# A change to a kernel

A Trainium2 kernel in raw Bass. Each change is traced through the code before it is run; then its result is given, and at the end why.

## The inputs

From the reference program:

~~~python
D_MODEL = 2048
BATCH = 1
SEQ = 256
DEPTH = 1
MIX_WIDTH = D_MODEL
RWKV_WIDTH = MIX_WIDTH // 2
RWKV_HEAD = 64
RWKV_HEADS = RWKV_WIDTH // RWKV_HEAD
DECAY_LORA = 64
AAA_LORA = 64
GATE_LORA = 160
RWKV_LN_EPS = 64e-5
ATT_WIDTH = MIX_WIDTH - RWKV_WIDTH
ATT_HEAD = 128
ATT_HEADS = ATT_WIDTH // ATT_HEAD
ATT_KV_HEADS = 2
IDX_HEADS = 16
IDX_HEAD = 64
TOPK_MAX = 256
Q_BLOCK = 128
ROPE_THETA = 500000.0
N_MEM = 256
CROSS_HEADS = 4
CROSS_HEAD = 128
D_FF = 4 * D_MODEL
NORM_EPS = 1e-5
RWKV_SPLITS = (RWKV_WIDTH, RWKV_WIDTH, RWKV_WIDTH, DECAY_LORA, AAA_LORA, GATE_LORA)
ATT_SPLITS = (ATT_WIDTH, ATT_KV_HEADS * ATT_HEAD, ATT_KV_HEADS * ATT_HEAD,
              IDX_HEADS * IDX_HEAD, IDX_HEAD, IDX_HEADS)
RWKV_COLS = sum(RWKV_SPLITS)
ATT_COLS = sum(ATT_SPLITS)
IN_COLS = RWKV_COLS + ATT_COLS
GRID_W = 64
CTX_LEN = 256
N_MIXERS = 3
N_MOD = 6
EPS = 1e-6
NEG_INF = -1e30
D_FF_2 = 5632
FFN_CONV = 3
CHUNK = 128
A_WIDTH = 2 * D_MODEL
A_GROUPS = 16
NA_HEADS = 16
def setup_inputs(seed=0):
    out = dict(first_inputs(seed))
    for name, value in second_inputs(seed + 1).items():
        if name != "x":
            out[name + "_2"] = value
    return out
def setup_inputs(seed=0):
    import zlib
    import numpy as np
    out = dict(_drawn_inputs(seed))
    spreads = {}
    factors = {'a0': 3.11,
     'k_k': 3.615,
     'lnx_w': 5.928,
     'lnx_b': 6.297,
     'norm_cross': 8.0,
     'norm_mem': 8.0,
     'norm_mlp': 7.546,
     'ffn_conv_b_2': 5.219}
    for name, (base, spread) in spreads.items():
        noise = np.random.default_rng([zlib.crc32(name.encode()), seed]).standard_normal(out[name].shape)
        drawn = base * np.exp(spread * noise) if base else spread * noise
        out[name] = jnp.asarray(drawn.astype(out[name].dtype))
    for name, factor in factors.items():
        out[name] = (out[name] * factor).astype(out[name].dtype)
    return out
~~~

## The kernel

This version passes the check below. Parts that the changes do not touch are left out, as marked.

~~~python
from contextlib import ExitStack
import numpy as np
import concourse.bass as bass
from concourse import mybir
F32 = mybir.dt.float32
F32R = mybir.dt.float32r
I32 = mybir.dt.int32
U8 = mybir.dt.uint8
ALU = mybir.AluOpType
ACT = mybir.ActivationFunctionType
AX_X = mybir.AxisListType.X
P = 128
# ... lines 13 to 29 left out
ADA_MLP = 128
# ... lines 31 to 41 left out
NPAR = _n
# ... lines 43 to 58 left out
def make_mixers(nc, at, sem, A, K, e):
    proj, par, col, one, ps, ident, act_in = (e[x] for x in "proj par col one ps ident act_in".split())
# ... lines 61 to 80 left out
    def temps(name, shape, early, early_stride, late, late_stride):
        first, rest = lane(name + "_", shape, early, early_stride), lane(name, shape, late, late_stride)
# ... lines 83 to 182 left out
    def gpsimd(pool):
# ... lines 184 to 201 left out
        evacuated = lambda n: pool.wait_ge(e["evac_done"], 8 + 4 * n)
# ... lines 203 to 270 left out
    def gate_a(act, i):
        for g in lanes:
            PT.wait(act, g, i, "g")
            PA.done(act.activation(gg[2 * (i % 2) + g][:, :], bank(i, g, "g")[:, T:2 * T], ACT.Copy), g, "gg")
# ... lines 275 to 297 left out
    def turned_a(act, i):
        for g in lanes:
            PT.wait(act, g, i, "tr")
            PA.done(act.activation(aw[i][g][:, :, :, 0:CH], by_head(bank(i, g, "tr")[:, 0:T]), ACT.Copy), g, "ta")
            PA.done(act.activation(tm[i][g][:, 0, :, :], bank(i, g, "tr")[:, T:2 * T].rearrange("p (a b) -> p a b", a=2),
                                   ACT.Copy), g, "tb")
            PA.done(act.activation(tm[i][g][:, 1:3, :, :], bank(i, g, "tv").rearrange("p (a b c) -> p a b c", a=2, b=2),
                                   ACT.Copy), g, "tc")
    def scalar(act):
        act.wait_ge(pre_d, 2)
        act.dma_start(lwa1[:, :, :, :], A["lora"][2:8].rearrange("n p b c -> p n b c")).then_inc(lw_in, 16)
        def unit(i):
            for g in lanes:
                CA.done(act.activation(xx[g][:, :, :, :].rearrange("p a b c -> p (a b) c"),
                                       i64.unsqueeze(1).to_broadcast([P, 8, CH]), ACT.Copy), g, "ey")
        def applied_v(i):
            for g in lanes:
                CT.wait(act, g, i, "w")
                CA.done(act.activation(aw[i][g][:, :, :, CH:P], ps[:, 4 * g + 2, 0:T].rearrange("p (h b f) -> p h b f", h=2, b=2),
                                       ACT.Copy), g, "zw")
        def product(i, lv):
            for g in lanes:
                CT.wait(act, g, i, f"p{lv}")
                CA.done(act.activation(pp[g][:, :, :], ps[:, 4 * g, 0:T].rearrange("p (a b) -> p a b", a=4), ACT.Copy),
                        g, f"c{lv}")
        def applied(i):
            for g in lanes:
                CT.wait(act, g, i, "au")
                CA.done(act.activation(pa[g][:, :, :, :], ps[:, 4 * g, :].rearrange("p (a b c) -> p a b c", a=2, b=2),
                                       ACT.Copy), g, "ac")
            for g in lanes:
                CD.wait(act, g, i, "r2")
                CA.done(act.activation(swap(y1[g][:, :]), ps[:, 4 * g + 1:4 * g + 3, P:T].rearrange("p c (b t) -> p c b t", b=2),
                                       ACT.Copy), g, "y1")
# ... lines 332 to 338 left out
        def high(i):
            for g in lanes:
                for z in lanes:
                    YD.wait(act, z, i, "yg")
                YA.done(act.activation(act_in[:, 2 * i + g, 0:T], yq[g][:, :], ACT.Copy), g, "hi")
# ... lines 344 to 390 left out
        for k in range(9):
            if k < 4:
                exponentials(k + 4)
            if k < 8:
# ... lines 395 to 397 left out
                HA.done(act.activation(pt[k % 2][:, :, :], ps[:, 4 * (k % 2) + 1, 0:384].rearrange("p (a b) -> p a b", a=3),
                                       ACT.Copy), 0, f"pc{k}")
            if k >= 1:
                q = k - 1
                HT.wait(act, 0, 0, f"o{q}")
                HA.done(act.activation(act_in[:, 8 + q, 0:T], ps[:, 4 * (q % 2), 0:T], ACT.Copy), 0, f"h{q}")
    def index_scalar(act, n):
# ... lines 405 to 434 left out
        if n == 62:
            IT.wait(act, 0, 0, "vt")
            IA.done(act.activation(proj[:, T_VA:T_VA + 2, 1:TW], ps[:, 1, :].rearrange("p (a b) -> p a b", a=2), ACT.Copy),
# ... lines 438 to 442 left out
        def d(name, ins, chain=False):
# ... lines 444 to 520 left out
        def jd(name, ins, chain=False):
# ... lines 522 to 539 left out
    def index_tensor(pe, g, s):
# ... lines 541 to 548 left out
        evacuated = lambda n: pe.wait_ge(e["evac_done"], 8 + 4 * n)
        if (g, s) == (3, 2):
            evacuated(3)
            for b in range(2):
                ins = pe.transpose(ps[:, 3, b * P:(b + 1) * P], proj[:, T_KI, 1 + b * P:1 + (b + 1) * P], ident[:, :])
# ... lines 554 to 584 left out
        if (g, s) == (7, 2):
            evacuated(7)
            for v in range(2):
                for b in range(2):
                    ins = pe.transpose(ps[:, 1, (2 * v + b) * P:(2 * v + b + 1) * P],
                                       proj[:, T_VA + v, 1 + b * P:1 + (b + 1) * P], ident[:, :])
# ... lines 591 to 616 left out
    def pd(dve, i, g, name, ins, chain=False):
# ... lines 618 to 675 left out
        def cd(i, g, name, ins, chain=False):
# ... lines 677 to 723 left out
        def yd_(i, g, name, ins, chain=False):
# ... lines 725 to 757 left out
        def hd_(name, ins, chain=False):
# ... lines 759 to 853 left out
    def spread(pe, out, x):
        for b in range(2):
            for hd in range(2):
                ins = pe.matmul(out[rows(hd), b * P:(b + 1) * P], x[:, 2 * b + hd:2 * b + hd + 1].to_broadcast([P, CH]), ident[:, :],
# ... lines 858 to 871 left out
    def turn_t(pe, i, which=lanes):
        for g in which:
# ... lines 874 to 878 left out
            for w, x in enumerate((ar[q], bk[q])):
                for b in range(2):
                    pe.transpose(bank(i, g, "tr")[:, (2 * w + b) * P:(2 * w + b + 1) * P], x[:, 0, b * P:(b + 1) * P],
                                 ident[:, :])
            for b in range(2):
                pe.transpose(bank(i, g, "tv")[:, b * P:(b + 1) * P], bk[q][:, 1, b * P:(b + 1) * P], ident[:, :])
                ins = pe.transpose(bank(i, g, "tv")[:, T + b * P:T + (b + 1) * P],
                                   tiles(2 * i + g)[2][:, b * P:(b + 1) * P], ident[:, :])
            PT.done(ins, g, "tr")
    def tensor(pe):
# ... lines 889 to 891 left out
        def chunk_products(i):
            for g in lanes:
# ... lines 894 to 897 left out
                if i == 0 and g:
                    pe.wait_ge(e["evac_done"], e["p_done"])
# ... lines 900 to 1035 left out
        def turned_p(k):
# ... lines 1037 to 1041 left out
            for b in range(3):
                ins = pe.transpose(ps[:, 4 * (k % 2) + 1, b * P:(b + 1) * P], sm[k][:, b * P:(b + 1) * P], ident[:, :])
# ... lines 1044 to 1161 left out
class Lin:
    def __init__(self, n0, g0, lens, iters):
        self.n0, self.g0, self.lens, self.iters, self.S = n0, g0, lens, iters, sum(lens)
        self.ends = [sum(lens[:k + 1]) for k in range(len(lens))]
        assert n0 % RING == 0 and self.S % RING == 0 and (iters == 1 or len(lens) % 2 == 0)
    def slot(self, i, p):
        return self.n0 + i * self.S + p
    def group(self, i, g):
        return self.g0 + i * len(self.lens) + g
    def tile(self, i, g, t):
        return 4 * self.group(i, g) + t
    def bank(self, g, t):
        return 4 * ((self.g0 + g) % 2) + t
def build(nc, A, out):
    ctx = ExitStack()
    def sem(name):
        return ctx.enter_context(nc.semaphore(name))
    def sems(names):
        return [sem(x) for x in names.split()]
    base = (nc.sbuf_base + 31) // 32 * 32
    room = nc.sbuf_usable_end - base - 32
    nc.alloc_sbuf_tensor("arena", [P, room], U8)
    K = 1024
    def at(name, shape, off, dt=F32, end=None):
        size = 4
        for d in shape[1:]:
            size *= d
        assert off + size <= (room if end is None else end), (name, off, size)
        return nc.alloc_sbuf_tensor_at(name, shape, dt, offset=base + off)
    O_RAW, O_HI, O_LO, O_XN, O_ACT, O_P = 16 * K, 32 * K, 48 * K, 64 * K, 96 * K, 128 * K
    O_KV = O_P + (NT * TW * 4 + 31) // 32 * 32
    O_ADA = O_KV + 8 * K
    O_PAR = O_ADA + 8 * K
    O_TMP = O_PAR + (NPAR * 4 + 31) // 32 * 32
    h = at("h", [P, DC, T], 0)
    raw = at("raw", [P, RING, SLOT], O_RAW)
    whi = at("whi", [P, RING, SLOT], O_HI, F32R)
    wlo = at("wlo", [P, RING, SLOT], O_LO, F32R)
    xn = at("xn", [P, DC, 2 * T], O_XN, F32R)
    act_in = at("act_in", [P, DC, 2 * T], O_ACT, F32R)
    proj = at("proj", [P, NT, TW], O_P)
    kv = at("kv", [P, 8, T], O_KV)
    adaw = at("adaw", [P, 2, SLOT], O_ADA)
    par = at("par", [P, NPAR], O_PAR)
    hl = at("hl", [P, 4, T], O_TMP)
    tt = at("tt", [P, 4, T], O_TMP + 4 * K)
    ss = at("ss", [P, T], O_TMP + 8 * K)
    rstd = at("rstd", [P, T], O_TMP + 9 * K)
    ident = at("ident", [P, P], O_TMP + 10 * K)
    ones = at("ones", [P, P], O_TMP + 10 * K + 512)
# ... lines 1212 to 1218 stand in the diff
    ssm = at("ssm", [P, T], O_P + 4 * K)
    nx = at("nx", [P, 2, T], O_P + 5 * K)
    qx = at("qx", [P, 4, T], O_P + 32 * K)
    vx = at("vx", [P, 4, 2, P], O_P + 36 * K)
    sx = at("sx", [P, 4, 2, T], O_P + 8 * K)
    pxt = at("pxt", [P, 2, 4, P], O_P + 44 * K)
    stx = at("stx", [P, 4, 4], O_PAR + 4 * (COL["spare"]))
    tg = at("tg", [P, 4, T], O_P + 32 * K)
    sg = at("sg", [P, T], O_P + 36 * K)
    adaq = at("adaq", [P, 2, SLOT], O_KV)
    adb = at("adb", [P, 8, 512], O_P + 32 * K)
    ada_land = [adaw[:, 0, :], adaw[:, 1, :], adaq[:, 0, :], adaq[:, 1, :]]
    vtk = at("vtk", [P, AWC // 2, 2, T], O_P)
    vmix = at("vmix", [P, AWC, T], O_P)
    wst = at("wst", [P, 16, P], O_ACT + 24 * K)
    wsr = [at("wsr0", [P, 16, P], O_KV), at("wsr1", [P, 16, P], O_ADA)]
    bsb = at("bsb", [P, 16, P], O_P + 40 * K, end=O_KV)
    ssq = at("ssq", [P, 2, 8], O_TMP + 11 * K + 736)
    scr = at("scr", [P, 16], O_TMP + 11 * K + 800)
    nfg = at("nfg", [P, DC], O_TMP + 11 * K + 928)
    nt = at("nt", [P, 8, 2], O_TMP + 11 * K + 864)
    avs = at("avs", [P, 8, 2], O_PAR + 4 * (COL["spare"]))
    zc = at("zc", [P, 4, T + 2], O_P)
    yc = at("yc", [P, 4, T], O_P + 8 * K)
    fin = at("fin", [P, DC, T], O_P + 16 * K)
    ps = ctx.enter_context(nc.psum_tensor("ps", [P, 8, 512], F32))
    def col(name, j=0, n=1):
        c = COL[name] + j
        return par[:, bass.ds(c, n)] if not isinstance(c, int) else par[:, c:c + n]
    def one(x):
        return x.rearrange("p a c -> p (a c)")
    L, n, g = {}, 0, 0
    for name, it, lens in [("w_in", 6, [8, 8]), ("mix_out", 1, [8] * 4), ("kv", 1, [8, 8]), ("q", 1, [8]),
                           ("o", 1, [2] * 4), ("mlp", 4, [8] * 8), ("a_v", 4, [8, 8]), ("a_uo", 2, [8] * 8),
                           ("ffn", 2, [8] * 12), ("ffn_tail", 1, [8] * 6 + [6] * 4)]:
        L[name] = Lin(n, g, lens, it)
        n += it * sum(lens)
        g += it * len(lens)
    NSLOT = n
    MEM_AT, CROSS_AT = 14, 9
    AHEAD = {"mix_out": "kv", "kv": "q", "q": "o", "o": "mlp", "mlp": "a_v", "a_v": "a_uo", "a_uo": "ffn",
             "ffn": "ffn_tail"}
    FED = ("w_in", "mlp", "a_v", "ffn")
    primed = lambda nm: 2 * RING if nm in FED else RING if nm in AHEAD.values() else 0
    LATE = ("q", "o", "mlp", "a_uo")
    TAIL_FIRST = ("q", "o", "mlp", "a_uo")
# ... lines 1265 to 1267 left out
    hi_done, lo_done, slot_used, tile_done, hl_done, evac_done = sems(
        "hi_done lo_done slot_used tile_done hl_done evac_done")
    ada_sum, ada_red, row_done, mod_done = sems("ada_sum ada_red row_done mod_done")
# ... lines 1271 to 1275 left out
    cols_zero, silu_done, h_normed, fin_done = sems("cols_zero silu_done h_normed fin_done")
# ... lines 1277 to 1280 left out
    NORM = {nm: k for k, nm in enumerate(["mix", "mem", "cross", "mlp", "final", "g0", "g1", "out"])}
    SQ, k = {}, 0
    for nm, c in [("mix", 16), ("mem", 16), ("cross", 16), ("mlp", 16), ("final", 32), ("g1", 16),
# ... lines 1284 to 1286 left out
    XP = {nm: 16 * k for k, nm in enumerate(["mix", "mem", "cross", "mlp", "g0", "g1"])}
    HS = {"mix_out": (0, "cross"), "o": (16, "mlp"), "mlp": (32, "final"), "a_uo": (96, "g1"),
          "ffn": (128, "out"), "ffn_tail": (160, "out")}
    SQ_AT = {"mix_out": SQ["cross"][0], "o": SQ["mlp"][0], "mlp": SQ["final"][0], "a_uo": SQ["g1"][0],
             "ffn": SQ["out"][0], "ffn_tail": SQ["out"][0]}
    stat_bank = {nm: L[ph].bank(0, 0) for nm, ph in [("mix", "w_in"),
                                                     ("mlp", "mlp"), ("final", "a_v"), ("g0", "a_v"),
                                                     ("g1", "ffn")]}
    stat_bank["mem"], stat_bank["cross"] = L["mix_out"].bank(0, 1), L["kv"].bank(1, 0)
    stat_bank["out"] = L["ffn_tail"].bank(10, 0)
    SPREADS = ["mix", "mlp", "g0", "g1", "out"]
    spread_bank = {nm: 4 - 4 * (stat_bank[nm] // 4) + 1 for nm in SPREADS}
    RS = {}
    def sums_h(nm, i):
        return nm != "ffn" and isinstance(i, int) and i == L[nm].iters - 1
    AI = {"mlp": 0, "a_uo": 64, "ffn": 96, "ffn_tail": 128}
# ... lines 1303 to 1309 left out
    mixer = make_mixers(nc, at, sem, A, K, dict(O_HI=O_HI, O_ACT=O_ACT, O_KV=O_KV, proj=proj, par=par,
                                                col=col, one=one, ps=ps, ident=ident, act_in=act_in,
                                                evac_done=evac_done, apart=apart, preload=preload, memx=memx, mem_in=mem_in, par_in=par_in,
                                                O_HL=O_TMP, O_RAW=O_RAW, O_ADA=O_ADA, xn_ready=xn_ready, sh_done=sh_done,
                                                p_done=8 + 4 * 12))
    norm_after = {"mlp": L["mlp"].g0, "final": L["a_v"].g0,
                  "g0": L["a_v"].g0, "g1": L["ffn"].g0, "out": L["ffn_tail"].g0 + 10}
    red_bank = {"g0": stat_bank["final"] + 1, "g1": stat_bank["g1"] + 1}
    FT = {"ffn": 0, "ffn_tail": 64}
    FC = {"ffn": 0, "ffn_tail": 32}
# ... lines 1320 to 1328 left out
    def cross_scalar(act, split):
        split(0, 0)
        preload(act, ACT.Exp)
        for k in range(6):
# ... lines 1333 to 1337 left out
            if 1 <= k <= 4:
# ... lines 1339 to 1342 left out
                XA.done(act.activation(pxt[:, q % 2, :, :], ps[:, 4 + q % 2, :].rearrange("p (a b) -> p a b", a=4),
                                       ACT.Copy), 0, f"pc{q}")
            if k == 4:
                split(0, 1)
            if k >= 2:
                q = k - 2
                XT.wait(act, 0, 0, f"o{q}")
                XA.done(act.activation(act_in[:, q, 0:T], ps[:, 6 + q % 2, 0:T], ACT.Copy), 0, f"h{q}")
# ... lines 1351 to 1380 left out
    def cross_tensor(pe):
# ... lines 1382 to 1385 left out
        def turned(k):
# ... lines 1387 to 1389 left out
            for b in range(2):
                for m in range(2):
                    ins = pe.transpose(ps[:, 4 + k % 2, (2 * m + b) * P:(2 * m + b + 1) * P], sx[:, k, b, m * P:(m + 1) * P],
                                       ident[:, :])
# ... lines 1394 to 1410 left out
    def rstd_scalar(act):
# ... lines 1412 to 1416 left out
        for k in range(4):
            w = slice(4 * k, 4 * k + 4)
            act.activation(wsr[0][:, w, :], wst[:, w, :], ACT.Copy, scale=avs[:, 3, 0:1]).then_inc(w_scaled, 1)
# ... lines 1420 to 1447 left out
    def mixing(pe, g, s):
# ... lines 1449 to 1455 left out
        pe.wait_ge(evac_done, 8 + 4 * (uo.g0 + g))
# ... lines 1457 to 1464 left out
    def _(sp):
        for q in range(4):
            sp.dma_start(h[:, 4 * q:4 * q + 4, :], A["xT"][:, 4 * q:4 * q + 4, :]).then_inc(x_in[q], 16)
        def load(n, r):
            sp.wait_ge(lo_done, n + 1)
            sp.dma_start(raw[:, r, :], A["stream"][bass.ds(n, 1), :, :].rearrange("a p c -> (a p) c"))\
              .then_inc(w_landed[r], 16)
        def load_ada(m, r):
            sp.wait_ge(ada_sum, 2 * m + 1)
            sp.dma_start(ada_land[r], A["ada"][bass.ds(m, 1), :, :].rearrange("a p c -> (a p) c"))\
              .then_inc(ada_landed[r], 16)
        def stream(n0, n1):
            with sp.Fori(0, (n1 - n0) // 4) as q:
                for r in range(4):
                    load(n0 + 4 * q + r, r)
        first = L["mix_out"].n0
        stream(0, first)
        mixer["sync"](sp)
        for r in range(RING):
            load(first + r, r)
        sp.wait_ge(mixer["lo"], mixer["lo_all"])
        def stream_with_ada(n0, m0, count):
            with sp.Fori(0, (count - 4) // 4) as q:
                for r in range(8):
                    if r % 2 == 0:
                        load_ada(m0 + 4 * q + r // 2, r // 2)
                    load(n0 + 4 + 8 * q + r, r % 4)
            for r in range(4):
                load_ada(m0 + count - 4 + r, r)
                load(n0 + 2 * count - 4 + r, r)
        mlp, a_v, uo = L["mlp"], L["a_v"], L["a_uo"]
        stream(first + 4, mlp.n0 + 4)
        stream_with_ada(mlp.n0, 0, ADA_MLP)
        stream(a_v.n0, a_v.n0 + 4)
        stream_with_ada(a_v.n0, ADA_MLP, ADA_V)
        stream(uo.n0, uo.n0 + 68)
        sp.wait_ge(mixed, 16)
        stream_with_ada(uo.n0 + 64, ADA_MLP + ADA_V, ADA_V)
        stream(L["ffn"].n0, NSLOT)
        for q in range(4):
            sp.wait_ge(fin_done, 4 * q + 4)
            sp.dma_start(out[:, 4 * q:4 * q + 4, :], fin[:, 4 * q:4 * q + 4, :]).then_inc(out_in, 16)
        sp.wait_ge(out_in, 64)
    @block.gpsimd
    def _(pool):
# ... lines 1510 to 1518 stand in the diff
                pool.wait_ge(stat_done, 1 if nm == "cross" else NORM[nm])
            if nm == "mem":
                pool.wait_ge(stat_done, 1)
                pool.sem_inc(ss_done, 1)
            for m in range(*SQ[nm]) if part is None else part:
                q, two = m - n0, nm == "final"
                pool.wait_ge(sq_done, m + 1)
                if m:
                    pool.wait_ge(ss_done, m)
                acc, new, first = (ssm, sqm[:, q % 4, :], q == 0) if nm == "mem" else (ss, tt[:, q % 4, :], q == 0)
                if two:
                    acc, new, first = (sg, tg[:, q // 2 % 4, :], q == 1) if q % 2 else (ss, tt[:, q // 2 % 4, :], q == 0)
                if first:
                    pool.tensor_copy(acc[:, :], new).then_inc(ss_done, 1)
                else:
                    pool.tensor_tensor(acc[:, :], acc[:, :], new, ALU.add).then_inc(ss_done, 1)
        mixer["gpsimd"](pool)
        sum_squares("mem")
        sum_squares("cross")
        for nm in ("mlp", "final", "g1", "out"):
            sum_squares(nm)
    @block.scalar
    def _(act):
        act.dma_start(par[:, :], A["par"]).then_inc(par_in, 16)
        act.dma_start(ident[:, :], A["const"][:, C_ID, :]).then_inc(const_in, 16)
        mixer["loads"](act)
        loop = looped(act)
        def split(lin):
            def f(i, p):
                r = p % RING
                act.wait_ge(w_landed[r], 16 * (lin.n0 // 4 + i * (lin.S // 4) + p // 4 + 1))
                act.wait_ge(slot_used, lin.slot(i, p) + 1)
                act.activation(whi[:, r, :], raw[:, r, :], ACT.Copy).then_inc(hi_done, 1)
            return f
        def half(lin, i, g, t):
            tile_wait(act, lin, i, g, t)
            act.wait_ge(evac_done, lin.tile(i, g, t) + 5)
            act.activation(hl[:, t, :], ps[:, lin.bank(g, t), T:2 * T], ACT.Copy).then_inc(hl_done, 1)
        def squares(src, dst, n0, chunks=range(DC)):
            for j in chunks:
                if j >= 4:
                    act.wait_ge(ss_done, n0 + j - 3)
                act.activation(dst[:, j % 4, :], src[:, j, :], ACT.Square).then_inc(sq_done, 1)
        def norm(nm):
            y, x = (nx[:, 1, :], nx[:, 0, :]) if nm in ("mem", "cross") else (nt[:, 1, :], nt[:, 0, :])
            act.wait_ge(rt_done, NORM[nm] + 1)
            act.activation(y, x, ACT.Sqrt, scale=-2.0).then_inc(rs_done, 1)
        def prepare(nm, shift=None, chunks=range(DC), ahead=None):
# ... lines 1567 to 1573 left out
        def residual(nm, i, down):
            def f(g):
                def q(t):
# ... lines 1577 to 1581 left out
                    if nm == "mlp":
# ... lines 1583 to 1587 left out
        def high(nm, i, m):
            act.wait_ge(r_done, AI[nm] + 16 * i + m + 1)
            act.activation(act_in[:, m, 0:T], tt[:, m % 4, :], ACT.Copy).then_inc(ah_done, 1)
        def run(nm, evac, aside=None):
            lin = L[nm]
            schedule(unrolled if nm in ("w_in", "a_v", "a_uo") else loop, lin.iters, lin.lens, split(lin), lambda i, g, t: evac(lin, i, g, t),
                     primed(nm), split(L[AHEAD[nm]]) if nm in AHEAD and nm not in LATE else None, aside, nm in TAIL_FIRST)
        act.wait_ge(cols_zero, 2)
# ... lines 1596 to 1605 left out
        def w_in(lin, i, g, t):
            def before(t):
                j = 8 * i + 4 * g + t
                if j in MIXED:
# ... lines 1610 to 1612 left out
                    act.wait_ge(evac_done, lin.tile(i, g, t) + 9)
# ... lines 1614 to 1618 left out
            if n == 20:
                mixer["lora_act"](act)
            if n == 60:
                mixer["late_loads"](act)
            mixer["index_scalar"](act, n)
        run("w_in", w_in, index)
        mixer["scalar"](act)
        act.wait_ge(mixer["lo"], mixer["lo_all"])
        def mem_norm(i, p):
            if p < 9:
                squares(memx, sqm, SQ["mem"][0], range(4 * (p - 5), 4 * (p - 4)))
            if p == MEM_AT:
                norm("mem")
            if MEM_AT + 1 < p <= MEM_AT + 1 + DC:
                prepare("mem", None, [p - MEM_AT - 2])
        act.wait_ge(mem_in, 16)
        run("mix_out", lambda lin, i, g, t: staged(t, lambda t: half(lin, i, g, t), residual("mix_out", i, 0)(g)),
            mem_norm)
        def cross_norm(i, p):
            if p == CROSS_AT:
                norm("cross")
            if CROSS_AT + 1 < p <= CROSS_AT + 1 + DC // 2:
                prepare("cross", None, range(2 * (p - CROSS_AT - 2), 2 * (p - CROSS_AT - 1)))
        def values(lin, b):
            if b > 1:
                return
            if b == 0:
                act.wait_ge(tile_done, 3 * lin.group(0, 1) + 3)
            else:
                act.wait_ge(slot_used, lin.slot(0, lin.ends[1]) + RING)
            act.activation(vx[:, :, b, :], ps[:, lin.bank(1, 2 * b), :].rearrange("p (a c) -> p a c", a=4), ACT.Copy)\
               .then_inc(evac_done, 2)
            act.sem_inc(hl_done, 2)
        run("kv", lambda lin, i, g, t: half(lin, i, g, t) if g == 0 else values(lin, t), cross_norm)
        run("q", half)
        cross_scalar(act, split(L["o"]))
        run("o", lambda lin, i, g, t: staged(t, lambda t: half(lin, i, g, t), residual("o", i, 0)(g)))
        split(L["mlp"])(0, 0)
        norm("mlp")
        split(L["mlp"])(0, 1)
        prepare("mlp", ahead=split(L["mlp"]))
        def mlp(lin, i, g, t):
            if g < 4:
                staged(t, lambda t: half(lin, i, g, t), lambda t: high("mlp", i, 4 * g + t))
            else:
                staged(t, lambda t: half(lin, i, g, t), residual("mlp", i, 4)(g))
# ... lines 1665 to 1671 stand in the diff
        rows("g0", ada, 16)
        split(L["a_v"])(0, 1)
        act.wait_ge(mod_done, 1)
        act.dma_start(wst[:, :, :], A["wsT"]).then_inc(mix_in, 16)
        act.dma_start(bsb[:, :, :], A["bsb"]).then_inc(mix_in, 16)
        prepare("g0", 0, ahead=split(L["a_v"]))
        def a_v(lin, i, g, b):
            if b > 1:
                return
            o = 2 * i + g
            if b == 0:
                act.wait_ge(tile_done, 3 * lin.group(i, g) + 3)
            else:
                act.wait_ge(slot_used, lin.slot(i, lin.ends[g]) + RING)
            v = vtk[:, 2 * o:2 * o + 2, b, :]
            act.activation(v, ps[:, lin.bank(g, 2 * b), :].rearrange("p (a c) -> p a c", a=2), ACT.Gelu_apprx_tanh)\
               .then_inc(evac_done, 2)
            act.wait_ge(evac_done, lin.tile(i, g, 2 * b + 1) + 9)
            act.activation(tt[:, 2 * b:2 * b + 2, :], v, ACT.Square, accum_out=ssq[:, b, o:o + 1]).then_inc(v_done, 1)
        run("a_v", a_v)
        act.sem_inc(hl_done, 32)
        rstd_scalar(act)
        def a_uo(lin, i, g, t):
            def gelu(t):
                act.wait_ge(evac_done, lin.tile(i, g, t) + 9)
                act.activation(tt[:, t, :], tt[:, t, :], ACT.Gelu_apprx_tanh).then_inc(g_done, 1)
            if g < 4:
                staged(t, lambda t: half(lin, i, g, t), gelu, lambda t: high("a_uo", i, 4 * g + t))
            else:
                staged(t, lambda t: half(lin, i, g, t), residual("a_uo", i, 4)(g))
        run("a_uo", a_uo)
        split(L["ffn"])(0, 0)
        norm("g1")
        rows("g1", adb, 8)
        split(L["ffn"])(0, 1)
        prepare("g1", 48, ahead=split(L["ffn"]))
        def ffn(nm, up):
            def f(lin, i, g, t):
                if g >= up:
                    return staged(t, lambda t: half(lin, i, g, t), residual(nm, i, up)(g))
                k4 = FT[nm] + 4 * (len(lin.lens) - 4) * i + 4 * g
                def middle(t):
                    act.wait_ge(evac_done, lin.tile(i, g, t) + 9)
                    apart(act)
                    a = FC[nm] + 16 * i + 2 * g + t % 2
                    c = COL["conv"] + 8 * a + 4 * (t // 2)
# ... lines 1718 to 1729 left out
        run("ffn", ffn("ffn", 8))
        run("ffn_tail", ffn("ffn_tail", 6))
        norm("out")
    @block.vector
    def _(dve):
        dve.sem_inc(lo_done, RING)
        dve.sem_inc(evac_done, 8)
        dve.sem_inc(ada_sum, 7)
# ... lines 1738 to 1747 left out
        def sum_ada(sums, n0, per=32):
            def f(i, p):
# ... lines 1750 to 1754 left out
                for c in range(2):
                    dst = sums[:, a, :] if isinstance(a, int) else one(sums[:, bass.ds(a, 1), :])
# ... lines 1757 to 1760 left out
                    else:
                        dve.wait_ge(ada_sum, 2 * n + c + 7)
                        ins = dve.scalar_tensor_tensor(dst, w, s, dst, ALU.mult, ALU.add)
                    ins.then_inc(ada_sum, 1)
            return f
        def add(lin, i, g, t, dst):
            dve.wait_ge(hl_done, lin.tile(i, g, t) + 1)
            dve.tensor_tensor(dst, ps[:, lin.bank(g, t), 0:T], hl[:, t, :], ALU.add).then_inc(evac_done, 1)
        def norm(nm, eps, width=D):
            dve.wait_ge(stat_done, NORM[nm] + (2 if nm == "final" else 1))
            b = stat_bank[nm]
            if nm in norm_after:
                dve.wait_ge(evac_done, 8 + 4 * norm_after[nm])
            wide = nm in ("mem", "cross")
            half_x, root, y, sq = ((nx[:, 0, :], nx[:, 1, :], rstd[:, :], nx[:, 1, :]) if wide else
                                   (nt[:, 0, :], nt[:, 1, :], nt[:, 4 if nm == "final" else 2, :], nt[:, 3, :]))
# ... lines 1777 to 1780 left out
            if nm == "g0":
# ... lines 1782 to 1794 left out
            if nm == "g0":
# ... lines 1796 to 1799 left out
        def prepare(nm, src, gain, shift=None, chunks=range(DC), ahead=None):
# ... lines 1801 to 1806 left out
            for j in chunks:
# ... lines 1808 to 1810 left out
                if nm == "g0" and j == 4:
# ... lines 1812 to 1823 left out
        def residual(nm, i, down, gate=None):
            def f(g):
                def q(t):
# ... lines 1827 to 1829 left out
                    elif nm == "mlp":
# ... lines 1831 to 1834 left out
                    dve.wait_ge(evac_done, L[nm].tile(i, g, t) + 9)
# ... lines 1836 to 1847 left out
        def run(nm, evac, aside=None):
            lin = L[nm]
            schedule(unrolled if nm in ("w_in", "a_v", "a_uo") else loop, lin.iters, lin.lens, split(lin), lambda i, g, t: evac(lin, i, g, t),
# ... lines 1851 to 1858 left out
        dve.wait_ge(cols_zero, 2)
# ... lines 1860 to 1888 left out
        dve.wait_ge(evac_done, 8 + 4 * L["o"].g0)
        cross_vector(dve, split(L["o"]))
        run("o", lambda lin, i, g, t: residual("o", i, 0)(g)(t))
        norm("mlp", EPS_1)
        split(L["mlp"])(0, 0)
        prepare("mlp", h, lambda j: col("norm_mlp", j), ahead=split(L["mlp"]))
        def mlp(lin, i, g, t):
            def up(t):
                m = 4 * g + t
                dve.wait_ge(ss_done, SQ_AT["mlp"])
                add(lin, i, g, t, tt[:, t, :])
                dve.wait_ge(evac_done, lin.tile(i, g, t) + 9)
                dve.scalar_tensor_tensor(tt[:, t, :], tt[:, t, :], 0.0, tt[:, t, :], ALU.max, ALU.mult)\
                   .then_inc(r_done, 1)
            if g < 4:
                staged(t, up, lambda t: low("mlp", i, 4 * g + t))
            else:
                residual("mlp", i, 4)(g)(t)
        run("mlp", mlp, sum_ada(ada, 0))
        norm("final", EPS_1)
        norm("g0", EPS_2)
        split(L["a_v"])(0, 0)
        def modulation(q0, n, gain, nm):
            dve.tensor_tensor(mod[:, q0:q0 + n].rearrange("p (a t) -> p a t", t=4),
                              ps[:, red_bank[nm], 0:n].rearrange("p (t a) -> p a t", t=4),
                              col("ada_b", q0, n).rearrange("p (a t) -> p a t", t=4), ALU.add).then_inc(mod_done, 1)
            k = 1 if nm == "g0" else 4
            dve.wait_ge(mod_done, k)
            dst = 96 if nm == "g0" else 96 + DC
# ... lines 1918 to 1920 left out
        dve.wait_ge(ada_red, 2)
        modulation(0, 64, 16, "g0")
        dve.tensor_tensor(nfg[:, :], mod[:, 96:96 + DC], col("norm_final", 0, DC), ALU.mult).then_inc(mod_done, 1)
        dve.wait_ge(mod_done, 3)
        prepare("g0", h, lambda j: nfg[:, j:j + 1], 0, ahead=split(L["a_v"]))
        def final_norm(i, p):
# ... lines 1927 to 1930 left out
            sum_ada(adb, ADA_MLP, 8)(i, p)
        run("a_v", lambda lin, i, g, t: None, final_norm)
# ... lines 1933 to 1948 left out
        def beside(i, p):
            if i == 1:
                sum_ada(adb, ADA_MLP)(i, p)
# ... lines 1952 to 1955 left out
        norm("g1", EPS_2)
        split(L["ffn"])(0, 0)
        dve.wait_ge(ada_red, 4)
        modulation(64, 32, 64, "g1")
        prepare("g1", h, lambda j: mod[:, 96 + DC + j:97 + DC + j], 48, ahead=split(L["ffn"]))
# ... lines 1961 to 1963 left out
        def ffn(nm, up):
# ... lines 1965 to 1992 left out
        run("ffn", ffn("ffn", 8))
        run("ffn_tail", ffn("ffn_tail", 6))
# ... lines 1995 to 2001 left out
    def _(pe):
        pe.sem_inc(slot_used, RING)
        def group(lin, i, g, x, ready, aside=None):
            p0 = lin.ends[g] - lin.lens[g]
            for s in range(lin.lens[g]):
# ... lines 2007 to 2009 left out
                pe.wait_ge(lo_done, lin.slot(i, p0 + s) + 1 + RING)
                for c in range(2):
                    kc = 2 * s + c
                    first, last = kc == 0, kc == 2 * lin.lens[g] - 1
                    if ready:
                        pe.wait_ge(ready[0], ready[1] + kc + 1)
                    for t in range(4):
                        if first:
                            pe.wait_ge(evac_done, lin.tile(i, g, t) + 1)
                        b = lin.bank(g, t)
                        w = slice(c * 512 + t * P, c * 512 + (t + 1) * P)
                        if not last:
                            pe.matmul(ps[:, b, :], whi[:, r, w], x[:, kc, :], start=first, stop=False)
                        ins = pe.matmul(ps[:, b, 0:T], wlo[:, r, w], x[:, kc, 0:T], start=False, stop=False)
                        if last:
                            ins = pe.matmul(ps[:, b, :], whi[:, r, w], x[:, kc, :], start=False, stop=True)
                            if t < 3:
                                ins.then_inc(tile_done, 1)
                ins.then_inc(slot_used, 1)
        def group_by_token(lin, i, g, ready):
            p0 = lin.ends[g] - lin.lens[g]
            for s in range(lin.lens[g]):
                r = (p0 + s) % RING
                pe.wait_ge(lo_done, lin.slot(i, p0 + s) + 1 + RING)
                for c in range(2):
                    kc = 2 * s + c
                    first, last = kc == 0, kc == 2 * lin.lens[g] - 1
                    if ready:
                        pe.wait_ge(xn_ready, ready + kc + 1)
                    w = slice(c * 512, (c + 1) * 512)
                    for b in range(2):
                        if first:
                            pe.wait_ge(evac_done, lin.tile(i, g, 2 * b + 1) + 1)
                        out = ps[:, lin.bank(g, 2 * b), :]
                        hi, lo = (xn[:, kc, k * T + b * P:k * T + (b + 1) * P] for k in range(2))
                        pe.matmul(out, hi, whi[:, r, w], start=first, stop=False)
                        pe.matmul(out, hi, wlo[:, r, w], start=False, stop=False)
                        ins = pe.matmul(out, lo, whi[:, r, w], start=False, stop=last)
                        if last and b == 0:
                            ins.then_inc(tile_done, 3)
                ins.then_inc(slot_used, 1)
        def run(nm, x, ready, aside=None):
            lin = L[nm]
            def body(i, _):
                for g in range(len(lin.lens)):
                    xx, rd = (x(g), ready(i, g)) if callable(x) else (x, ready)
                    group(lin, i, g, xx, rd, aside)
            for i in range(lin.iters):
                body(i, i == lin.iters - 1)
        def stat(nm, after=None):
            b = stat_bank[nm]
            pe.wait_ge(ss_done, SQ[nm][1])
            if after is not None:
                pe.wait_ge(evac_done, 4 * after + 1)
            if nm in ("mem", "cross"):
                pe.matmul(ps[:, b, 0:T], ones[:, :], (ssm if nm == "mem" else ss)[:, :], start=True, stop=True)\
                  .then_inc(stat_done, 1)
                return
            for k, x in enumerate((ss, sg) if nm == "final" else (ss,)):
                for c in range(2):
                    ins = pe.matmul(ps[:, b, 2 * k + c:2 * k + c + 1], x[:, c * P:(c + 1) * P], ones[:, 0:1], start=True, stop=True)
                ins.then_inc(stat_done, 1)
        def spread(nm):
            b = spread_bank[nm]
            pe.wait_ge(rstd_done, RS[nm])
            for k in (2, 4) if nm == "g0" else (2,):
                for c in range(2):
                    o = T * (k == 4) + c * P
                    ins = pe.matmul(ps[:, b, o:o + P], nt[:, k, c:c + 1].to_broadcast([P, P]), ident[:, :], start=True, stop=True)
            ins.then_inc(spread_done, 1)
        pe.wait_ge(cols_zero, 6)
        for _ in range(20):
            pe.matmul(ps[:, stat_bank["mix"] + 2, 0:P], ones[:, :], ones[:, :], start=True, stop=True)
        for j in range(DC):
            pe.wait_ge(sq_done, j + 1)
            for c in range(2):
                ins = pe.matmul(ps[:, stat_bank["mix"] + c, 0:1], tt[:, j % 4, c * P:(c + 1) * P], ones[:, 0:1],
                                start=j == 0, stop=j == DC - 1)
            ins.then_inc(stat_done if j == DC - 1 else ss_done, 1)
        pe.wait_ge(const_in, 16)
        spread("mix")
        lin = L["w_in"]
        for i in range(lin.iters):
            for g in range(2):
                group(lin, i, g, xn, (xn_ready, XP["mix"]) if i + g == 0 else None,
                      lambda g, s: mixer["index_tensor"](pe, 2 * i + g, s))
        mixer["tensor"](pe)
        pe.wait_ge(mixer["lo"], mixer["lo_all"])
        def mem_norm(g, s):
            if (g, s) == (1, 2):
                pe.wait_ge(evac_done, 8 + 4 * L["mix_out"].group(0, 1))
                stat("mem")
            if (g, s) == (2, 0):
                pe.wait_ge(rt_done, NORM["mem"] + 1)
        run("mix_out", act_in, None, mem_norm)
        def cross_norm(g, s):
            if (g, s) == (0, 5):
                stat("cross", L["kv"].group(0, 1))
        group(L["kv"], 0, 0, xn, (xn_ready, XP["mem"]), cross_norm)
        pe.wait_ge(rt_done, NORM["cross"] + 1)
        group_by_token(L["kv"], 0, 1, XP["mem"])
        run("q", act_in, (xn_ready, XP["cross"]))
        pe.wait_ge(evac_done, 8 + 4 * L["o"].g0)
        cross_tensor(pe)
        XD.wait(pe, 0, 0, "lo3")
        run("o", act_in, None)
        stat("mlp", L["mlp"].g0)
# ... lines 2117 to 2138 stand in the diff
        for i in range(lin.iters):
            for g in range(2):
                group_by_token(lin, i, g, XP["g0"] if i + g == 0 else None)
        for i in range(uo.iters):
# ... lines 2143 to 2149 stand in the diff
        run("ffn", lambda g: xn if g < 8 else act_in,
            lambda i, g: {0: (xn_ready, XP["g1"]), 8: (ai_ready, AI["ffn"] + 16 * i)}.get(g))
        run("ffn_tail", lambda g: xn if g < 6 else act_in,
            lambda i, g: {6: (ai_ready, AI["ffn_tail"])}.get(g))
        stat("out", L["ffn_tail"].g0 + 10)
        spread("out")
    ctx.close()
def _chunks(v):
    return np.asarray(v, np.float32).reshape(-1, P).T
def _slots(w, groups):
    rows = w.shape[0]
    outs = []
    for cols in groups:
        parts = [w[:, a:b] if b > a else np.zeros((rows, a - b), w.dtype) for a, b in cols]
        g = np.concatenate(parts, 1) if len(parts) > 1 else parts[0]
        assert g.shape[1] == 512, g.shape
        outs.append(g.reshape(rows // 256, 2, P, 512).transpose(0, 2, 1, 3).reshape(rows // 256, P, SLOT))
    return outs
def _plain(w, c0=0, n=None, r0=0, r1=None):
    n = w.shape[1] if n is None else n
    return _slots(w[r0:r1], [[(c, c + 512)] for c in range(c0, c0 + n, 512)])
def _arrays(x):
    f = {k: np.asarray(v) for k, v in x.items()}
    w_in = f["w_in"][0]
    lo = 3072
    z = lambda n: (n, 0)
    groups = [[(512 * g, 512 * g + 512)] for g in range(6)]
    groups += [[(3360 + 512 * g, 3872 + 512 * g)] for g in range(5)]
    groups += [[(lo, lo + 128), (lo + 128, lo + 256), (lo + 256, lo + 288), z(96), (5920, 6000), z(48)]]
    groups = [groups[11]] + groups[9:11] + groups[6:8] + [groups[8]] + groups[2:4] + groups[0:2] + groups[4:6]
    s = _slots(w_in, groups)
    s += _plain(f["w_mix_out"][0])
    s += _plain(f["w_kv_cross"][0])
    s += _plain(f["w_q_cross"][0])
    s += _plain(f["w_o_cross"][0])
    up, down = f["w_up"][0], f["w_down"][0]
    for q in range(4):
        s += _plain(up, D * q, D)
        s += _plain(down, r0=D * q, r1=D * q + D)
    a_in, a_out = f["a_w_in_2"][0], f["a_w_out_2"][0]
    s += _plain(a_in, 4096, 4096)
    for q in range(2):
        s += _plain(a_in, D * q, D)
        s += _plain(a_out, r0=D * q, r1=D * q + D)
    fu, fd = f["ffn_w_up_2"][0], f["ffn_w_down_2"][0]
    for a, b in ((0, 2048), (2048, 4096), (4096, FF2)):
        s += _slots(fu, [[(c, c + 256), (FF2 + c, FF2 + c + 256)] for c in range(a, b, 256)])
        s += _plain(fd, r0=a, r1=b)
    stream = np.concatenate(s, 0)
    ada = np.concatenate(_plain(f["ada_w_2"][0]), 0)
# ... lines 2200 to 2254 left out
    return {
        "xT": feat(f["x"][0]), "memT": feat(f["mem"][0]), "pos": f["positions"].astype(np.int32), "stream": stream,
        "ada": ada, "par": par, "const": const, "masks": masks, "lora": lora,
# ... lines 2258 to 2272 left out
~~~

## The check

Each version is built for the chip and then run in the instruction-level simulator with its race detector on. The run must end, and the outputs must be finite and agree with the reference within bounds. A version can fail by a data race, a semaphore race, a deadlock, NaN or inf, wrong values, a read of memory that it has not written, or a refusal by the build. The simulator fills memory that was never written with NaN and refuses most reads of bytes that still belong to an earlier tile.

## Change 1, to the kernel above

~~~diff
--- before.py
+++ after.py
@@ -1212,7 +1212,7 @@
     mod = at("mod", [P, 96 + 2 * DC], O_TMP + 11 * K)
     silu_c = at("silu_c", [P, DC], O_TMP + 11 * K + 512)
     zero = at("zero", [P, 1], O_TMP + 11 * K + 576)
-    pick = at("pick", [P, 31], O_TMP + 11 * K + 608)
+    pick = at("pick", [P, 35], O_TMP + 11 * K + 608)
     ada = at("ada", [P, 16, 512], O_P)
     memx = at("memx", [P, DC, T], O_KV)
     sqm = at("sqm", [P, 4, T], O_P)
@@ -1510,9 +1510,9 @@
         pool.memset(proj[:, :, 0:1], 0.0).then_inc(cols_zero, 1)
         pool.memset(zero[:, :], 0.0).then_inc(cols_zero, 1)
         pool.memset(ones[:, :], 1.0).then_inc(cols_zero, 1)
-        pool.memset(pick[:, 0:15], 0.0).then_inc(cols_zero, 1)
-        pool.memset(pick[:, 15:16], 1.0).then_inc(cols_zero, 1)
-        pool.memset(pick[:, 16:31], 0.0).then_inc(cols_zero, 1)
+        pool.memset(pick[:, 0:3], 0.0).then_inc(cols_zero, 1)
+        pool.memset(pick[:, 3:4], 1.0).then_inc(cols_zero, 1)
+        pool.memset(pick[:, 4:35], 0.0).then_inc(cols_zero, 1)
         def sum_squares(nm, part=None):
             n0 = SQ[nm][0]
             if NORM[nm] > 0 and nm != "mem":
@@ -1665,7 +1665,7 @@
         run("mlp", mlp)
         def rows(nm, sums, n):
             act.wait_ge(ada_red, 1 if nm == "g0" else 3)
-            act.activation(sums[0:n, 0, :], ps[0:n, red_bank[nm], :], ACT.Copy).then_inc(row_done, 1)
+            act.activation(sums[:, 0, :], ps[:, red_bank[nm], :], ACT.Copy).then_inc(row_done, 1)
         split(L["a_v"])(0, 0)
         norm("final")
         norm("g0")
@@ -2117,22 +2117,23 @@
         spread("mlp")
         run("mlp", lambda g: xn if g < 4 else act_in,
             lambda i, g: {0: (xn_ready, XP["mlp"]), 4: (ai_ready, AI["mlp"] + 16 * i)}.get(g))
-        def reduce_modulation(nm, after, sums, n, part):
-            b = red_bank[nm]
+        def reduce_modulation(nm, after, sums, n):
+            b, rounds = red_bank[nm], n // 4
             pe.wait_ge(evac_done, 4 * after + 2)
-            for a in part:
-                pe.wait_ge(ada_sum, 7 + 2 * ((0 if nm == "g0" else ADA_MLP) + 8 * a + 8))
-                ins = pe.matmul(ps[0:n, b, :], pick[:, 15 - a:15 - a + n], sums[:, a, :], start=a == 0, stop=a == n - 1)
-            if n - 1 in part:
-                ins.then_inc(ada_red, 1)
+            pe.wait_ge(ada_sum, 7 + 2 * ((0 if nm == "g0" else ADA_MLP) + 8 * n))
+            for r in range(rounds):
+                for j in range(4):
+                    ins = pe.matmul(ps[32 * j:32 * j + 32, b, :], pick[:, 3 - r:35 - r], sums[:, rounds * j + r, :],
+                                    start=r == 0, stop=r == rounds - 1)
+            ins.then_inc(ada_red, 1)
         def turn_modulation(nm, sums, n):
             pe.wait_ge(row_done, 1 if nm == "g0" else 2)
             for t in range(4):
-                ins = pe.transpose(ps[:, red_bank[nm], t * n:(t + 1) * n], sums[0:n, 0, t * P:(t + 1) * P], ident[0:n, 0:n])
+                ins = pe.matmul(ps[:, red_bank[nm], t * n:(t + 1) * n].rearrange("p (j r) -> p j r", j=4), sums[:, 0, t * P:(t + 1) * P],
+                                ident[:, :].rearrange("p (j q) -> p j q", j=4)[:, :, 0:n // 4], start=True, stop=True)
             ins.then_inc(ada_red, 1)
-        reduce_modulation("g0", L["a_v"].g0, ada, 16, range(10))
+        reduce_modulation("g0", L["a_v"].g0, ada, 16)
         stat("final", L["a_v"].g0)
-        reduce_modulation("g0", L["a_v"].g0, ada, 16, range(10, 16))
         turn_modulation("g0", ada, 16)
         spread("g0")
         lin = L["a_v"]
@@ -2143,7 +2144,7 @@
             for g in range(8):
                 group(uo, i, g, xn if g < 4 else act_in, (ai_ready, AI["a_uo"] + 16 * i) if g == 4 else None,
                       (lambda g, s: mixing(pe, g, s)) if i == 0 else None)
-        reduce_modulation("g1", L["ffn"].g0, adb, 8, range(8))
+        reduce_modulation("g1", L["ffn"].g0, adb, 8)
         stat("g1", L["ffn"].g0)
         turn_modulation("g1", adb, 8)
         spread("g1")
~~~

### Trace

1. Hunks in diff order.
- `pick` grows from 31 to 35 fp32 columns, same offset.
- Three GpSimd memsets of `pick`: the single 1.0 moves from column 15 to column 3.
- `rows` copies all 128 PSUM partitions into `sums[:, 0, :]`, formerly `0:n`.
- `reduce_modulation` loses `part`, waits once on `ada_sum`, and writes four 32-partition blocks of `red_bank`, `rounds` = 4 (g0) or 2 (g1).
- `turn_modulation` replaces transposes by matmuls against selected `ident` columns.
- The g0 reduction is no longer split around `stat("final")`. The g1 call loses its range.

2. Bytes of `pick`. It starts at 11K+608, and 35*4 = 140 bytes end at 748. `ssq = at("ssq", [P, 2, 8], O_TMP + 11 * K + 736)` covers 736 to 800. The old end was 732. Columns 32, 33 and 34 of `pick` are therefore `ssq[:, 0, 0:3]`. `at` asserts only `off + size <= room`, so the overlap builds. Does it corrupt anything?

3. Writers of those bytes in printed order. GpSimd `pool.memset(pick[:, 4:35], 0.0)` is the sixth increment of `cols_zero`, and PE holds `pe.wait_ge(cols_zero, 6)`. ScalarE writes `accum_out=ssq[:, b, o:o + 1]` in `a_v`, with o = 0, 1, 2 and b = 0 hitting columns 32 to 34. PE reads `pick[:, 3 - r:35 - r]` for g0 before a_v and for g1 after it.

4. g0 against `ssq`. At g0 nothing has written `ssq`, so the columns are zero. Is ScalarE's first accumulator write behind PE's read? It waits on `tile_done` of the first a_v group, which PE increments on a matmul issued after the reduction. The Trainium skill's tensor page says matmuls start and end in program order, so the read is over. The memset also precedes, through PE's wait for 6.

5. g1 against `ssq`. r = 0 reads columns 3:35. Column 3 is 1.0, giving output row 32j; columns 32, 33, 34 give rows 32j+29, 30, 31 a finite nonzero product of ssq and `adb`. r = 1 reads 2:34: column 3 gives row 32j+1, and columns 32, 33 again land on rows 32j+30, 31. The wanted rows 32j and 32j+1 see only zeros and the 1.0. The pollution is real; whether it reaches `mod` depends on step 8.

6. Does an order stand between the `ssq` write and the g1 read? The write increments `v_done`. ScalarE later scales `wst` with `avs[:, 3, 0:1]` and increments `w_scaled`, and `avs` carries the v statistics. The lines that wait on `v_done` and on `w_scaled` in `mixing` are left out. On the printed side, g1 stands after all of a_uo, and its `evac_done` threshold needs `add` on DVE, which waits `hl_done`, incremented by ScalarE activations queued long after the accumulator writes. ScalarE is strict FIFO by the skill, and its v instructions also each carry their own increment. The reverse damage, `pick` clobbering `ssq`, needs a later `pick` write; none is printed.

7. Reduction by hand, g0, n = 16. r = 0: j = 0..3 write partitions 0:32, 32:64, 64:96, 96:128 from `sums` 0, 4, 8, 12, with start. r = 3: window 0:32 puts the 1.0 at output row 3, `sums` 3, 7, 11, 15, stop. Row 32j+r holds the sum for a = 4j+r. Could four open groups in one bank clear one another? The PSUM page of the Trainium skill gives the zero region as the bank times the written quadrants, and calls groups in different quadrants independent. Each block is exactly one quadrant, so later matmuls still accumulate. Output width is 512 fp32, one bank; K is 128 in all, so no different row tiles meet in the bank. Column tiles at 0, 32, 64 and 96 are legal starts there. Every partition of the bank is written. For g1: r = 0 uses 0, 2, 4, 6 and r = 1 uses 1, 3, 5, 7; a = 2j+r.

8. Turn by hand. Stationary is `sums[:, 0, t*P:(t+1)*P]`, K = 128, M = 128. Moving is `ident` viewed [P, 4, 32] cut to [P, 4, n/4], so N = 16 or 8. Output column t*n + j*(n/4) + r is row 32j+r, that is a = (n/4)*j + r. This is the old layout, read by `modulation` as `p (t a)`. Rows 32j+29..31 meet ident columns that are never selected, and their factor in every selected column is 0.0. Finite times zero adds nothing; ssq is a sum of 512 GELU squares, so finite. Each t starts its own write, clears bits but not data, and nothing accumulates across t, so the repeated start is harmless. Both operands are fp32 and start at partition 0; the output view is contiguous.

9. `rows` now reads 128 partitions. g0 waits `ada_red` 1 and g1 waits 3; the increments are reduce 1, turn 2, reduce 3, turn 4. The last matmul, j = 3 with r last, carries the reduce increment. Matmuls complete in order, so the other quadrants have landed. The write covers `sums[:, 0, :]`, whose old contents PE reads only before that increment. Turn waits `row_done` 1 or 2 before overwriting the bank.

10. Waits. g0: 7 + 2*128 = 263, equal to the old a = 15 value. g1: 7 + 2*(128+64) = 391, equal to the old a = 7 value. The single wait comes before every `sums` read. Bank wait `4 * after + 2` is kept: tile 4(after-2)+1 is evacuated at its index plus 9 = 4*after+2, so bank b, the `red_bank`, is free.

11. Can putting the full g0 wait ahead of `stat("final")` lock? 263 needs all 128 ada slots. DVE sums them in `run("mlp", mlp, sum_ada(ada, 0))`, 4 iterations of 32, before `norm("final", EPS_1)`. SP's last ada load for m = 127 needs 255 = 7 + 2*124, supplied by m = 123. Its interleaved loads end at mlp slot n0+255, needing only mlp splits. GpSimd's final sums need `stat_done` 4, given by the mlp stat. Nothing in that chain needs the final stat. ScalarE's `norm("final")` comes after its mlp run.

12. `cols_zero` still gets six increments. Memsets cover 0:3, 3:4 and 4:35 without a hole, so no `pick` column is unwritten. Left-out DVE setup lines are unseen; no printed line clears `ssq` early.

13. Weighing. The riskiest new access is the g1 read of `pick[:, 3:35]` through three `ssq` columns. It pollutes only rows 29 to 31 of each quadrant, and `[:, :, 0:n // 4]` drops them; ordering follows through ScalarE's queue and `evac_done`. Quadrant-wise start flags and the earlier full wait also hold. The forecast is that the version passes; the residual risk is an unseen early `ssq` write or a builder rule on partition 96.

Verdict before the run: it passes the check (chance of passing: 82 in 100).

### Result

The version read memory that it had not written, or went out of bounds.

~~~text
RuntimeError: Attempt to read data for sbuf tensor pick_68 (id: 26) accessed memory that's potentially conflicting with
  - ssq_89 (line 1190, 
~~~

## Trying a fix

Steps 2 and 5 found it: the cut message's read is of pick_68, and its conflicting owner is ssq_89, to which "line 1190" belongs. Harmless products do not excuse the shared bytes 736 to 748; disjoint storage is needed. Shifting `ssq`, `scr`, `nt` and `nfg` by 32 bytes keeps alignment.

~~~diff
--- before.py
+++ after.py
@@ -1234,8 +1234,8 @@
     wsr = [at("wsr0", [P, 16, P], O_KV), at("wsr1", [P, 16, P], O_ADA)]
     bsb = at("bsb", [P, 16, P], O_P + 40 * K, end=O_KV)
-    ssq = at("ssq", [P, 2, 8], O_TMP + 11 * K + 736)
-    scr = at("scr", [P, 16], O_TMP + 11 * K + 800)
-    nfg = at("nfg", [P, DC], O_TMP + 11 * K + 928)
-    nt = at("nt", [P, 8, 2], O_TMP + 11 * K + 864)
+    ssq = at("ssq", [P, 2, 8], O_TMP + 11 * K + 768)
+    scr = at("scr", [P, 16], O_TMP + 11 * K + 832)
+    nfg = at("nfg", [P, DC], O_TMP + 11 * K + 960)
+    nt = at("nt", [P, 8, 2], O_TMP + 11 * K + 896)
     avs = at("avs", [P, 8, 2], O_PAR + 4 * (COL["spare"]))
     zc = at("zc", [P, 4, T + 2], O_P)
~~~

`pick` ends at 748, before `ssq` at 768. The four moved tensors of 64 bytes each then run to 832, 896, 960 and 1024 without touching, so the g1 windows read only their own zeros and the 1.0. The new risk is space: the last 32 bytes, 992 to 1024, must lie within `room` and be unused by left-out tensors. A later fault in the reduction may also have been hidden, but passing is likelier. Chance of passing: 80 in 100.

The patched version passed the check.

The run confirms that `ssq`, `scr`, `nt` and `nfg` fit at offsets 768, 832, 896 and 960, with the end at 1024 inside `room`; it was not run on a chip. The patch cures the aliasing, adds no wait and keeps all of change 1. It gives up the 32 bytes from 992. The run does not show how close `room` is. Tensors may also be placed in left-out lines; the pass shows only that the check met no conflict over the moved bytes, not that no left-out tensor shares them.

## Why change 1 failed

The check refuses most reads of bytes that still belong to an earlier tile, and for such a read the last name to write a byte decides, not the value read. Among printed lines the g1 read of `pick[:, 3 - r:35 - r]`, after `accum_out=ssq[:, b, o:o + 1]`, is the likely one. Before the change, 31 columns ended at 732, short of `ssq`.

On a chip (not run) the printed arithmetic shows no harm. The stray values reach only rows 29 to 31 of each quadrant. Turning selects offsets 0 and 1, and finite values there meet zeros of `ident`. By that arithmetic the patch would change no output on a chip; what it removes is the shared storage, and with it the aliased read that the checker refuses.

The trace in hindsight. Step 2 found the overlap, and step 5 found the very read: "columns 32, 33, 34 give rows 32j+29, 30, 31 a finite nonzero product". The error was in how this was judged. Steps 5, 6 and 8 asked whether the order held and whether the stray values reached `mod`, then step 13 closed on `[:, :, 0:n // 4]` dropping them. It was assumed that a harmless value makes a harmless read.

Steps 3, 5 and 6 already held what was needed: `ssq` wrote after the memset of `pick`, and no later write under the name `pick` is printed before g1. Step 13 also misplaced the remaining risk in an unseen early `ssq` write or a rule on partition 96. The printed a_v write suffices, and the patched version passes with its blocks at partition 96 unchanged.

To carry over. When a tensor placed by byte offset grows, compare its new end with the next tensor's offset, and for each shared byte ask which name wrote it last before every read. In this simulator most reads through the other name fail even if the value is later discarded.
